# A change to a kernel

A Trainium2 kernel in raw Bass. Each change is traced through the code before it is run; then its result is given, and at the end why.

## The inputs

From the reference program:

~~~python
D_MODEL = 2048
BATCH = 1
SEQ = 256
DEPTH = 2
N_MIXERS = 2
PLE_DIM = 256
D_FF = ((8 * D_MODEL // 3 + 255) // 256) * 256
EPS = 1e-6
GM_WIDTH = D_MODEL
GM_CHUNK = 128
GM_HEAD_DIM = 128
GM_HEADS = GM_WIDTH // GM_HEAD_DIM
S5_WIDTH = D_MODEL
S5_GROUP = 16
S5_GROUPS = S5_WIDTH // S5_GROUP
S5_STATE = 64
DT_MIN = 1e-3
DT_MAX = 1e-1
N_A = (DEPTH + 1) // 2
N_B = DEPTH // 2
kernel_name = "hybrid_gmlp_s5_interleaved_trunk"
~~~

The reference program's inputs, by name, type and shape:

~~~text
x: float32 [1, 256, 2048]
p: float32 [2, 1, 256, 256]
norm_mix: float32 [2, 2048]
norm_ffn: float32 [2, 2048]
norm_ple: float32 [2, 2048]
norm_final: float32 [2048]
gm_w_in: float32 [1, 2048, 4096]
gm_ln_g: float32 [1, 2048]
gm_ln_b: float32 [1, 2048]
gm_w_s: float32 [1, 16, 128, 128]
gm_b_s: float32 [1, 16, 128]
gm_w_out: float32 [1, 2048, 2048]
s5_w_in: float32 [1, 2048, 2048]
s5_a_re: float32 [1, 128, 64]
s5_a_im: float32 [1, 128, 64]
s5_log_dt: float32 [1, 128]
s5_b_re: float32 [1, 128, 64, 16]
s5_b_im: float32 [1, 128, 64, 16]
s5_c_re: float32 [1, 128, 16, 64]
s5_c_im: float32 [1, 128, 16, 64]
s5_d: float32 [1, 2048]
s5_w_out: float32 [1, 2048, 4096]
ffn_w1: float32 [2, 2048, 5632]
ffn_w3: float32 [2, 2048, 5632]
ffn_w2: float32 [2, 5632, 2048]
ple_w_gate: float32 [2, 2048, 2048]
ple_w_proj: float32 [2, 256, 2048]
~~~

## The kernel

This version passes the check below. Parts that the changes do not touch are left out, as marked.

~~~python
import math
from contextlib import ExitStack
import concourse.bass as bass
from concourse import mybir
F32 = mybir.dt.float32
F32R = mybir.dt.float32r
I32 = mybir.dt.int32
ACT = mybir.ActivationFunctionType
ALU = mybir.AluOpType
AX = mybir.AxisListType
P = 128
TOK = 256
D = 2048
KB = D // P
DFF = 5632
NW = 512
QB = NW // P
NT = D // NW
# ... lines 19 to 24 left out
GROUPS = 128
CH = 16
ST = 64
T = 8
NC = TOK // T
PAIRS = GROUPS // 2
QP = 4
GB = 8
DUOS = KB // 2
DP = 2 * QP
STAGES = [("v", NT, 8), ("us", NT, 8), ("out0", NT, 8),
# ... lines 36 to 54 left out
def start(stage, n=0):
    return INDEX[stage, n, 0]
def end(stage, n):
    return INDEX[stage, n, DEPTH_OF[stage] - 1] + 1
def odd_up(stage, n):
    return stage[:2] == "up" and n % 2 == 1
def taken_by_dve(stage, n):
    return stage[:2] in ("dn",) or stage == "out0" or odd_up(stage, n)
COLUMNS = sorted(((end(s, n), s, n) for s, cols, _ in STAGES for n in range(cols)))
ACT_COUNT, Z_COUNT, X_COUNT = {}, {}, {}
for _, s_, n_ in COLUMNS:
    if not taken_by_dve(s_, n_):
        ACT_COUNT[s_, n_] = len(ACT_COUNT) + 1
    if s_ in ("us", "gate0", "gate1") or odd_up(s_, n_) or (s_ == "out1" and n_ % 2):
        Z_COUNT[s_, n_] = len(Z_COUNT) + 1
    if s_ in ("out0", "gate0", "gate1") or s_[:2] == "dn" or (s_ == "out1" and n_ % 2):
        X_COUNT[s_, n_] = len(X_COUNT) + 1
BANKS, OWNER = {}, {}
for s_, n_, j_ in ORDER:
    if j_ == 0:
        if (s_, n_) == ("out1", 2):
            BANKS[s_, n_] = 6
        else:
            c_ = len(OWNER)
            BANKS[s_, n_] = 2 * (c_ % 2)
            OWNER[c_] = (s_, n_)
TURN_OF = {key: c for c, key in OWNER.items()}
QUADS = [("x", n, n, 4 * n, 0, None, 4 + 2 * (n % 2)) for n in range(NT)]
def quads(stage, cols, block, row, after):
    for i, n in enumerate(cols):
        last = i == len(cols) - 1 and stage[:2] != "up" or stage == "gate0"
        at = end(stage, n) + (after if last else 6 if row is None else 7)
        QUADS.append((stage, n, i, block + 4 * i, row, at, 4 if last else None))
quads("us", range(NT), 16, None, 2)
quads("out0", range(NT), 0, 2, 1)
# ... lines 90 to 104 left out
OUT_GOES = [QUADS[q][5] for q in MOVED]
COMES_IN = [QUADS[q][5] + 3 for q in MOVED]
def moved_before(stage, n):
    return sum(end(*QUADS[q][0:2]) < end(stage, n) for q in MOVED)
OPERAND = {"v": (0, "x"), "us": (0, "x"), "out0": (16, "us"), "up0a": (0, "out0"), "dn0a": (16, "up0a"),
           "up0b": (0, "out0"), "dn0b": (16, "up0b"), "gate0": (0, "dn0b"), "win": (24, "gate0"), "out1": (0, None),
           "up1a": (24, "out1"), "dn1a": (0, "up1a"), "up1b": (24, "out1"), "dn1b": (0, "up1b"), "gate1": (24, "dn1b")}
RMS = {"v": 0, "us": 0, "up0a": 1, "up0b": 1, "gate0": 2, "win": 3, "up1a": 4, "up1b": 4, "gate1": 5}
# ... lines 113 to 119 stand in the diff
WT_AT = [start("v", 2) + 2, start("v", 2) + 6]
PT1_AT = start("up1a") + 5
LAST = start("gate1", NT - 1)
DEEP = DEPTH_OF["gate1"]
W0 = start("win")
U_AT = [W0 + 8 * n + 9 for n in range(NT)]
INTO_AT = [W0 + 8 * (d // 2) + 16 + d % 2 for d in range(DUOS)]
OUT_AT = [W0 + 8 * (d // 2) + 20 + 2 * (d % 2) for d in range(DUOS - 2)] + [W0 + 44, W0 + 46]
# ... lines 128 to 143 left out
        self.eng, self.sem, self.n = eng, sem, 0
# ... lines 145 to 148 left out
def trunk(nc, x, p, norm_mix, norm_ffn, norm_ple, norm_final, gm_w_in, gm_ln_g, gm_ln_b, gm_w_s, gm_b_s,
# ... lines 150 to 152 left out
    with ctx:
        def sem(name):
            return ctx.enter_context(nc.semaphore(name))
# ... lines 156 to 160 left out
        def place(name, shape, dt=F32, at=None):
            size = 4
            for s in shape[1:]:
                size *= s
            if at is None:
                at = top[0]
                top[0] += (size + 31) // 32 * 32
                assert top[0] <= base + ARENA, name
            return nc.alloc_sbuf_tensor_at(name, shape, dt, offset=at)
# ... lines 170 to 179 left out
        ZT = place("ZT", [P, 4, QB, 2, 32], at=s_at)
        HT = place("HT", [P, 4, QB, 2, 32], at=z_at)
        pt_at = top[0]
        PT = place("PT", [P, 2, 2 * TOK], F32R)
        IDENT = place("IDENT", [P, P])
        VEC = place("VEC", [P, 8, KB])
# ... lines 186 to 190 left out
        RHO = place("RHO", [P, PAIRS])
# ... lines 192 to 196 left out
        MASKC = place("MASKC", [P, CH])
# ... lines 198 to 201 left out
        def f_view(name, shape, off, dt=F32):
            size = 4
            for s in shape[1:]:
                size *= s
            assert off * KBYTE + size <= 48 * KBYTE + 512, name
            return place(name, shape, dt, at=f_at + int(off * KBYTE))
        def op_view(name, shape, off, dt=F32):
            return place(name, shape, dt, at=op_at + int(off * KBYTE))
        WN = op_view("WN", [P, HEADS, P], 32)
        NAT = op_view("NAT", [P, P], 40)
        AN = op_view("AN", [PAIRS, 3, P], 41)
        LDN = op_view("LDN", [PAIRS, 2], 43)
# ... lines 214 to 217 left out
        V = f_view("V", [P, 2, D], 0)
        WT = f_view("WT", [P, HEADS, P], 16)
        LAMA = f_view("LAMA", [P, 2, PAIRS, T], 24)
        LAMD = f_view("LAMD", [P, 2, PAIRS, T], 28)
        PW = f_view("PW", [P, 18, PAIRS], 32)
        LP = f_view("LP", [P, 2, T + 1, PAIRS], 36.5)
        SCR = f_view("SCR", [P, 4, 4, PAIRS], 41.25)
        FAC = f_view("FAC", [P, 2, PAIRS], 46.5)
        TURN = f_view("TURN", [P, 2, PAIRS], 47)
        SA = f_view("SA", [P, 3, PAIRS], 47.5)
# ... lines 228 to 234 stand in the diff
        QT = f_view("QT", [P, QP, 2, CH, T], 16)
        DT = f_view("DT", [P, QP, 2, CH, T], 20)
        QS = f_view("QS", [P, QP * 2, 4, 32], 32)
        TA = f_view("TA", [P, QP, CH, T], 36)
        TB = f_view("TB", [P, QP, CH, T], 38)
        EXPF = f_view("EXPF", [P, T * (CH * T + 1)], 40)
        EXP = EXPF[:, 0:T * CH * T].rearrange("p (j c i) -> p j c i", c=CH, i=T)
        EXPD = EXPF[:, :].rearrange("p (j x) -> p j x", x=CH * T + 1)
        BBAR = f_view("BBAR", [P, 2, QP, CH], 44.125)
        BB = f_view("BB", [P, 2, QP, 2 * CH], 44.625)
        DG = f_view("DG", [P, CH], 45.625)
        BRAW = f_view("BRAW", [P, 2, QP, CH], 46)
        TQ = [f_view(f"TQ{i}", [P, 2, QP, 2, P], 8 * i) for i in range(2)]
        TD = [f_view(f"TD{i}", [P, 2, QP, 2, P], 16 + 8 * i) for i in range(2)] + [op_view("TD2", [P, 2, QP, 2, P], 8)]
        TKK = [f_view(f"TK{i}", [P, 2, GB, P], 32 + 8 * i) for i in range(2)] + [op_view("TK2", [P, 2, GB, P], 16)]
# ... lines 250 to 255 left out
        UT = place("UT", [P, 2, NW // 32, NC], at=pt_at)
        UP = [op_view(f"UP{i}", [P, 2, QB, QP, NC], 24 + 4 * i) for i in range(2)]
        YP = place("YP", [P, 2, T, 2, CH], at=s_at)
        YG = place("YG", [P, 2, T, NC], at=s_at + 2 * KBYTE)
        VAL = f_view("VAL", [P, 2, NW], 0)
        GF = f_view("GF", [P, D], 0)
        ON = f_view("ON", [P, 2, D], 8)
        HIX = op_view("HIX", [P, DEEP, TK * NW], 0, F32R)
        LOX = [op_view("LOX0", [P, 3, TK * NW], 36, F32R), f_view("LOX1", [P, DEEP - 3, TK * NW], 24, F32R)]
        PS = ctx.enter_context(nc.psum_tensor("PS", [P, 8, NW], F32))
        tabq = nc.dram_tensor("tabq", (KB, P, QP * 2 * P), F32).ap()
        tabd = nc.dram_tensor("tabd", (KB, P, QP * 2 * P), F32).ap()
# ... lines 268 to 273 stand in the diff
        hi_ready = sem("hi_ready")
        lo_ready = sem("lo_ready")
        split_used = sem("split_used")
        act_took = sem("act_took")
        z_ready = sem("z_ready")
        x_ready = sem("x_ready")
        turned = sem("turned")
        operand_hi = sem("operand_hi")
        operand_ready = sem("operand_ready")
# ... lines 283 to 303 left out
        p_turned = sem("p_turned")
        wt_done = sem("wt_done")
        wt_ready = sem("wt_ready")
        ln_in = sem("ln_in")
        v_ready = sem("v_ready")
        ln_var = sem("ln_var")
        ln_root = sem("ln_root")
        mixed = sem("mixed")
        angle_ready = sem("angle_ready")
# ... lines 313 to 319 stand in the diff
        b_in = sem("b_in")
        b_used = sem("b_used")
        q_ready = sem("q_ready")
        d_ready = sem("d_ready")
        qs_ready = sem("qs_ready")
        taps_done = sem("taps_done")
        exp_ready = sem("exp_ready")
        own_ready = sem("own_ready")
# ... lines 328 to 360 left out
        def acc(stage, n):
            b = BANKS[stage, n]
            return PS[:, b:b + 2, :]
        def feature_major(bank, h):
            return PS[:, bank + h, :].rearrange("p (k t) -> p k t", t=TOK)
# ... lines 366 to 373 left out
        def weight_of(stage, n, j):
# ... lines 375 to 377 left out
            if stage == "us":
                return gm_w_in[0], 2 * j, NW * n
            if stage == "out0":
# ... lines 381 to 394 left out
        def _(sp):
            done = [0]
            def load():
                t = done[0]
                w, k, col = weight_of(*ORDER[t])
                if t >= RING:
                    sp.wait_ge(lo_ready, t - (RING - 1))
                sp.dma_start(RAW[:, t % RING, :].rearrange("p (k n) -> p k n", k=TK),
                             w.rearrange("(k p) n -> p k n", p=P)[:, k:k + TK, col:col + NW]).then_inc(raw_in[t % RING], 16)
                done[0] += 1
            def move_out(k):
                sp.wait_ge(zt_ready, k + 1)
                sp.dma_start(zd[:, :], ZT[:, :, :, :, :].rearrange("p c m h a -> p (c m h a)")).then_inc(zd_out, 16)
            def move_in(k):
                sp.wait_ge(zd_out, 16 * (k + 1))
                for c in range(4):
                    sp.dma_start(HT[32 * c:32 * c + 32, :, :, :, :].rearrange("p i m h a -> p i (m h a)"),
                                 zd.rearrange("(i b) (c n) -> c b i n", i=4, c=4)[c]).then_inc(ht_in, 16)
            def loads_to(t):
                while done[0] <= min(t, TILES - 1):
                    load()
                    for k in range(len(MOVED)):
                        if done[0] - 1 == OUT_GOES[k]:
                            move_out(k)
                        if done[0] - 1 == COMES_IN[k]:
                            move_in(k)
            def load_x(n):
                sp.dma_start(X[:, :, NW * n:NW * n + NW],
# ... lines 423 to 431 left out
            rows = 2 * KB
            for v in (norm_ffn, norm_ple, norm_final, s5_d):
                v = v.rearrange("(k p) -> k p", p=P) if len(v.shape) == 1 else v.rearrange("l (k p) -> (l k) p", p=P)
                sp.dma_start(NAT[rows:rows + v.shape[0], :], v).then_inc(vec_in, 16)
                rows += v.shape[0]
            loads_to(start("out0") + 7)
            sp.wait_ge(mixed, NT)
            for ri, cw in enumerate((s5_c_re, s5_c_im)):
                sp.dma_start(CN[:, ri, :, :], cw[0].rearrange("(b g) c s -> (g c) b s", g=GB)).then_inc(c_in, 16)
            def load_b(b):
                if b:
                    sp.wait_ge(b_used, b)
                for ri, bw in enumerate((s5_b_re, s5_b_im)):
                    sp.dma_start(BRAW[:, ri, :, :], bw[0].rearrange("(q g) s c -> (g s) q c", g=2)[:, QP * b:QP * b + QP, :]
# ... lines 446 to 451 stand in the diff
                    sp.wait_ge(rot_ready, 1)
                ri, half = i // 2, i % 2
                size = PAIRS // 2 * NC
                sp.dma_start(tabe[ri, :, size * half:size * half + size],
                             ROT[:, ri, PAIRS // 2 * half:PAIRS // 2 * (half + 1), :].rearrange("p q k -> p (q k)")
                             ).then_inc(rot_out, 16)
            for b in range(KB):
                loads_to(BUILD_A[b] + 6)
                if b + 1 < KB:
                    load_b(b + 1)
                loads_to(BUILD_A[b] + 10)
                sp.wait_ge(qs_ready, b + 1)
                for pb in range(4):
                    sp.dma_start(tabq[b].rearrange("(c j) (q s a) -> j q c s a", c=4, s=4, a=32)[:, :, :, pb, :],
                                 QS[32 * pb:32 * pb + 32, :, :, :]).then_inc(q_out, 16)
                sp.wait_ge(d_ready, b + 1)
                sp.dma_start(tabd[b], DT[:, :, :, :, :].rearrange("p q r c j -> p (q r c j)")).then_inc(d_out, 16)
                loads_to(BUILD_B[b] + 11)
                sp.wait_ge(own_ready, b + 1)
                sp.dma_start(tabk[b], EXP[:, :, :, :].rearrange("p j c i -> p (j c i)")).then_inc(k_out, 16)
            loads_to(start("up1a") + 4)
            sp.dma_start(PN[:, :, :], p[1, 0].rearrange("(h p) d -> p h d", p=P)).then_inc(p1_in, 16)
            loads_to(start("gate1") + 4)
            sp.dma_start(GF[:, :], norm_final.unsqueeze(0).to_broadcast([P, D])).then_inc(g_in, 16)
            loads_to(TILES)
            sp.wait_ge(on_s, 1)
            sp.wait_ge(on_v, 1)
            sp.dma_start(out[0, 0:P, :], ON[:, 0, :]).then_inc(out_done, 16)
            sp.wait_ge(on_v, 2)
            sp.dma_start(out[0, P:TOK, D // 2:], ON[:, 1, D // 2:]).then_inc(out_done, 16)
            sp.wait_ge(out_done, 16 * 3)
        @block.gpsimd
        def _(pool):
            step = Chain(pool, pool_chain)
# ... lines 486 to 494 left out
            pool.dma_start(LG[:, 0, :], gm_ln_g[0].unsqueeze(0).to_broadcast([P, D])).then_inc(ln_in, 16)
            pool.dma_start(LG[:, 1, :], gm_ln_b[0].unsqueeze(0).to_broadcast([P, D])).then_inc(ln_in, 16)
# ... lines 497 to 507 left out
            step(G_.tensor_copy(LAMD[:, :, :, T - 1], LP[:, :, 1, :]))
            pair_row = lambda i: RA[:, 0, 4 * i:4 * i + 4, :].rearrange("p a b -> p (a b)")
            step(G_.tensor_copy(ROTP[:, 0, :, :], TURN[:, :, :]))
            for m in range(1, 5):
                re, im = ROTP[:, m - 1, 0, :], ROTP[:, m - 1, 1, :]
                G_.tensor_tensor(pair_row(0), re, re, ALU.mult)
                G_.tensor_tensor(pair_row(1), im, im, ALU.mult)
                step(G_.tensor_tensor(pair_row(2), re, im, ALU.mult))
                G_.tensor_tensor(ROTP[:, m, 0, :], pair_row(0), pair_row(1), ALU.subtract)
                step(G_.tensor_tensor(ROTP[:, m, 1, :], pair_row(2), pair_row(2), ALU.add))
            pool.wait_ge(v_ready, NT)
            G_.memset(ROT[:, 0, :, 0:1], 1.0)
            step(G_.memset(ROT[:, 1, :, 0:1], 0.0))
            size = PAIRS // 2
            for m in range(5):
                n = 1 << m
                for h in range(2):
                    pairs = slice(size * h, size * h + size)
                    old = ROT[:, :, pairs, 0:n]
                    turn = lambda ri: ROTP[:, m, ri, pairs].unsqueeze(1).unsqueeze(3).to_broadcast([P, 2, size, n])
                    G_.tensor_tensor(RA[:, :, :, 0:n], old, turn(0), ALU.mult)
                    step(G_.tensor_tensor(RB[:, :, :, 0:n], old, turn(1), ALU.mult))
                    G_.tensor_tensor(ROT[:, 0, pairs, n:2 * n], RA[:, 0, :, 0:n], RB[:, 1, :, 0:n], ALU.subtract)
                    step(G_.tensor_tensor(ROT[:, 1, pairs, n:2 * n], RA[:, 1, :, 0:n], RB[:, 0, :, 0:n], ALU.add))
            G_.memset(EXP[:, :, :, :], 0.0).then_inc(rot_ready, 1)
            pool.wait_ge(rot_ready, 1)
            small = lambda i: TA[:, i, :, :].rearrange("p c j -> p (c j)")[:, 0:QP * CH].rearrange("p (q c) -> p q c", q=QP)
            shape = [P, QP, CH, T]
            for b in range(KB):
                pairs = slice(QP * b, QP * b + QP)
                fac = lambda ri: FAC[:, ri, pairs].unsqueeze(2).to_broadcast([P, QP, CH])
# ... lines 539 to 545 left out
                step(G_.tensor_tensor(BBAR[:, 1, :, :], small(2), small(3), ALU.add))
                bbar = lambda ri: BBAR[:, ri, :, :].unsqueeze(3).to_broadcast(shape)
                down = lambda ri: LAMD[:, ri, pairs, :].unsqueeze(2).to_broadcast(shape)
# ... lines 549 to 553 left out
                step(G_.tensor_tensor(TB[:, :, :, :], bbar(1), down(1), ALU.mult))
                step(G_.tensor_tensor(QT[:, :, 0, :, :], TA[:, :, :, :], TB[:, :, :, :], ALU.subtract))
                G_.tensor_tensor(TA[:, :, :, :], bbar(0), down(1), ALU.mult)
                step(G_.tensor_tensor(TB[:, :, :, :], bbar(1), down(0), ALU.mult))
                G_.tensor_tensor(QT[:, :, 1, :, :], TA[:, :, :, :], TB[:, :, :, :], ALU.add).then_inc(q_ready, 1)
                pool.wait_ge(q_ready, b + 1)
                if b:
                    pool.wait_ge(taps_done, b)
                    pool.wait_ge(d_out, 16 * b)
# ... lines 563 to 571 stand in the diff
                step(G_.tensor_tensor(DT[:, :, 0, :, :], TA[:, :, :, :], TB[:, :, :, :], ALU.add))
                G_.tensor_tensor(TA[:, :, :, :], c(1), up(0), ALU.mult)
                step(G_.tensor_tensor(TB[:, :, :, :], c(0), up(1), ALU.mult))
                G_.tensor_tensor(DT[:, :, 1, :, :], TA[:, :, :, :], TB[:, :, :, :], ALU.subtract).then_inc(d_ready, 1)
                pool.wait_ge(d_ready, b + 1)
            def decay(d):
                G_.tensor_copy(RT[d % 2][:, :, 1:NC],
                               RHO[:, DP * d:DP * d + DP].unsqueeze(2).to_broadcast([P, DP, NC - 1])).then_inc(rt_ready, 1)
            pool.wait_ge(split_used, end("dn0b", NT - 1))
# ... lines 581 to 603 left out
            pool.wait_ge(q_out, 64 * KB)
            pool.wait_ge(d_out, 16 * KB)
            pool.wait_ge(k_out, 16 * KB)
# ... lines 607 to 620 left out
            for n in range(NT - 1):
                f = slice(NW * n, NW * n + NW)
                pool.wait_ge(x_ready, X_COUNT["gate1", n])
                G_.tensor_tensor(ON[:, :, f], X[:, :, f], GF[:, f].unsqueeze(1).to_broadcast([P, 2, NW]), ALU.mult).then_inc(xg_ready, 1)
        @block.scalar
        def _(act):
            A_ = nc.scalar
            done = [0]
            def section():
# ... lines 630 to 636 left out
                A_.activation(hi_of(t), RAW[:, t % RING, :], ACT.Copy).then_inc(hi_ready, 1)
            def until(t):
                while done[0] < t + RING - 1:
                    section()
            def high(q):
# ... lines 642 to 644 left out
                for h in range(2):
                    if bank is not None:
                        act.wait_ge(turned, 2 * BY_PE.index(q) + h + 1)
                    if row is None and bank is None:
                        A_.activation(OP[:, block_:block_ + QB, P * h:P * h + P].rearrange("p m (i a) -> p m i a", a=32),
                                      HT[:, :, :, h, :].rearrange("p i m a -> p m i a"), ACT.Copy).then_inc(operand_hi, 1)
                    elif row is None:
                        A_.activation(OP[:, block_ + 2 * h:block_ + 2 * h + 2, 0:TOK], feature_major(bank, h),
                                      ACT.Copy).then_inc(operand_hi, 1)
                    else:
                        for m in (2 * h, 2 * h + 1):
                            k = 4 * QUADS[q][2] + m
                            if bank is None:
                                last = A_.activation(OP[:, block_ + m, 0:TOK].rearrange("p (h i a) -> p h i a", h=2, a=32),
                                                     HT[:, :, m, :, :].rearrange("p i h a -> p h i a"),
                                                     ACT.Identity, scale=VEC[:, row, k:k + 1])
                            else:
# ... lines 662 to 664 left out
                                last = A_.activation(high_, whole, ACT.Identity, scale=VEC[:, row, k:k + 1])
                        last.then_inc(operand_hi, 1)
            def quad_of(stage, n, hook):
                q = FIRST_Q[stage] + n
                until(QUADS[q][5] + (QUADS[q][6] is not None))
                high(q)
            def take(stage, n, dst, func, scaled=True):
# ... lines 672 to 675 left out
                act.wait_ge(split_used, end(stage, n))
                for th in range(2):
                    if scaled:
                        last = A_.activation(dst(th), acc(stage, n)[:, th, :], func, scale=RC[:, RMS[stage], th:th + 1])
                    else:
                        last = A_.activation(dst(th), acc(stage, n)[:, th, :], func)
# ... lines 682 to 684 left out
            def root(i):
                act.wait_ge(ms_ready, i + 1)
                A_.activation(ROOT[:, :], MS[:, :], ACT.Sqrt, bias=EPSB[:, 0:1]).then_inc(root_ready, 1)
            act.dma_start(NAT[0:2 * KB, :], norm_mix.rearrange("l (k p) -> (l k) p", p=P)).then_inc(mix_in, 16)
            act.wait_ge(vec_turned, 1)
            A_.activation(VEC[:, 0:2, :].rearrange("p v k -> p (v k)"), PS[:, 0, 0:2 * KB], ACT.Copy).then_inc(vec_ready, 1)
# ... lines 691 to 704 left out
            for n in range(NT):
                if n == 1:
                    until(SET_AT + 1)
                    act.wait_ge(set_done, 1)
                    A_.activation(VEC[:, 2:8, :].rearrange("p v k -> p (v k)"), PS[:, 6, 2 * P + 2 * KB:3 * P], ACT.Copy).then_inc(vec_ready, 1)
                    act.wait_ge(vec_ready, 2)
                    A_.activation(SA[:, :, :], PS[:, 6, 0:3 * PAIRS].rearrange("p (v k) -> p v k", v=3), ACT.Copy)
                    A_.activation(BSC[:, :], PS[:, 6, 3 * PAIRS:3 * PAIRS + HEADS], ACT.Copy).then_inc(p_ready, 1)
                    act.wait_ge(p_turned, 1)
                    A_.activation(PT[:, :, 0:TOK], PS[:, 7, :].rearrange("p (k t) -> p k t", t=TOK), ACT.Copy).then_inc(pt_hi, 1)
                if n == 2:
                    for i in range(2):
                        until(WT_AT[i] + 1)
                        act.wait_ge(wt_done, i + 1)
                        A_.activation(WT[:, 8 * i:8 * i + 8, :].rearrange("p (b h) t -> p b (h t)", b=2),
                                      PS[:, 6:8, :], ACT.Copy).then_inc(wt_ready, 1)
                        if i == 0:
                            act.wait_ge(angle_ready, 1)
                            A_.activation(PW[:, 8:10, :], PW[:, 8:10, :], ACT.Sin).then_inc(sine_ready, 1)
                until(end("v", n))
                take("v", n, lambda th: V[:, th, NW * n:NW * n + NW], ACT.Gelu_apprx_tanh)
            for n in range(NT):
                if n == 0:
                    until(end("v", NT - 1) + 1)
                    act.wait_ge(ln_var, 1)
                    A_.activation(LNR[:, :, :], MV[:, :, 1:2], ACT.Sqrt, bias=EPSB[:, 0:1]).then_inc(ln_root, 1)
                else:
                    quad_of("us", n - 1, 1)
# ... lines 733 to 754 stand in the diff
                until(BUILD_B[b] + 1)
                act.wait_ge(taps_done, b + 1)
                if b:
                    act.wait_ge(k_out, 16 * b)
                taps = PS[:, 6, 0:P].rearrange("p (c d) -> p c d", d=T)
                for j in range(T):
                    last = A_.activation(EXP[:, j, :, j:T], taps[:, :, 0:T - j], ACT.Copy)
                last.then_inc(exp_ready, 1)
            def ups(stage, pairs, first_block=None):
                for i in range(pairs):
                    if i:
                        quad_of(stage, i - 1, 1)
                    until(end(stage, 2 * i))
# ... lines 768 to 772 left out
                quad_of(stage, pairs - 1, 1)
            def downs(stage, i):
                for n in range(NT):
                    quad_of(stage, n, 1)
                until(end(stage, NT - 1) + 4)
                root(i)
            def gates(stage, i):
                for n in range(NT):
                    until(end(stage, n))
                    take(stage, n, in_s, ACT.Sigmoid)
                    if n == NT - 1:
                        until(end(stage, n) + 2)
                        root(i)
                        act.wait_ge(root_ready, i + 1)
                        for h in range(2):
                            act.dma_start(rootd[h].unsqueeze(1), ROOT[:, h:h + 1]).then_inc(root_out, 16)
                    quad_of(stage, n, 2)
# ... lines 790 to 793 left out
            tables(KB - 1)
            downs("dn0b", 2)
            gates("gate0", 3)
            until(end("gate0", NT - 1) + 5)
# ... lines 798 to 807 left out
            def spread_u(n):
# ... lines 809 to 811 left out
                for i in range(4):
                    act.dma_start(UP[n % 2][i:P:4, :, :, :, :].rearrange("p g m q k -> p g (m q k)"),
                                  ud.rearrange("(i g c) (h n) -> i (c h) g n", g=2, c=CH, h=2)[i]).then_inc(up_in, 16)
            def take_y(d):
# ... lines 816 to 818 left out
                for g in range(2):
                    last = A_.activation(YP[:, :, :, g, :].rearrange("p b i c -> p b c i"),
                                         PS[:, OUT_BANK[d] + g, 0:2 * P].rearrange("p (b c i) -> p b c i", b=2, i=T),
                                         ACT.Gelu_apprx_tanh)
                last.then_inc(yp_ready, 1)
            def y_high(d):
                act.wait_ge(yg_ready, d + 1)
                A_.activation(OP[:, 2 * d:2 * d + 2, 0:TOK].rearrange("p b (k i) -> p b k i", i=T),
                              YG[:, :, :, :].rearrange("p b i k -> p b k i"), ACT.Copy).then_inc(y_hi, 1)
            for g in range(5, 62):
                until(W0 + g)
                for n in range(NT):
                    if W0 + g == end("win", n):
                        if n:
                            act.wait_ge(ut_ready, n)
                        take("win", n, in_z, ACT.Copy)
# ... lines 835 to 843 left out
                if W0 + g == end("out1", 0):
                    act.wait_ge(in_done, DUOS)
                    take("out1", 0, lambda th: VAL[:, th, :], ACT.Copy, scaled=False)
                if W0 + g == end("out1", 1):
                    take("out1", 1, in_s, ACT.Sigmoid, scaled=False)
                if W0 + g == end("out1", 2):
                    act.wait_ge(z_ready, Z_COUNT["out1", 1])
                    take("out1", 2, lambda th: VAL[:, th, :], ACT.Copy, scaled=False)
            quad_of("out1", 0, 2)
            for n in range(1, NT):
                if n > 1:
                    until(end("out1", 2 * n))
                    take("out1", 2 * n, lambda th: VAL[:, th, :], ACT.Copy, scaled=False)
                until(end("out1", 2 * n + 1))
                take("out1", 2 * n + 1, in_s, ACT.Sigmoid, scaled=False)
                quad_of("out1", n, 2)
            until(end("out1", 2 * NT - 1) + 5)
# ... lines 861 to 863 left out
            A_.activation(PT[:, :, 0:TOK], PS[:, 7, :].rearrange("p (k t) -> p k t", t=TOK), ACT.Copy).then_inc(pt_hi, 1)
# ... lines 865 to 871 left out
            for th in range(2):
                act.wait_ge(half_done, th + 1)
                A_.activation(S[:, th, :], acc("gate1", NT - 1)[:, th, :], ACT.Sigmoid, scale=RC[:, 5, th:th + 1]).then_inc(half_s, 1)
                act.wait_ge(ms_ready, 7 + th)
                A_.activation(ROOT[:, th:th + 1], MS[:, th:th + 1], ACT.Sqrt, bias=EPSB[:, 0:1]).then_inc(root_ready, 1)
# ... lines 877 to 880 left out
                A_.activation(ON[:, th, f], ON[:, th, f], ACT.Copy, scale=RC[:, 6, th:th + 1]).then_inc(on_s, 1)
# ... lines 882 to 884 left out
        def _(dve):
            step = Chain(dve, dve_chain)
# ... lines 887 to 895 left out
            def until(t):
                while done[0] < t + RING - 1:
                    section()
            def low(q):
                stage, n, _, block_, row, _, bank = QUADS[q]
                for h in range(2):
# ... lines 902 to 912 left out
                    else:
                        for m in (2 * h, 2 * h + 1):
                            k = 4 * QUADS[q][2] + m
                            b = block_ + m
                            if bank is None:
                                for th in range(2):
                                    last = V_.scalar_tensor_tensor(
# ... lines 920 to 923 left out
                            else:
# ... lines 925 to 928 left out
                                last = V_.scalar_tensor_tensor(low_, whole, VEC[:, row, k:k + 1], high_, ALU.mult, ALU.subtract)
                        last.then_inc(operand_ready, 1)
            def quad_of(stage, n, hook):
                q = FIRST_Q[stage] + n
                until(QUADS[q][5] + (2 if QUADS[q][6] is not None else 0))
                low(q)
# ... lines 935 to 941 left out
            def move_z(stage, n):
                if (stage, n) in MOVED_OF:
                    dve.wait_ge(z_ready, Z_COUNT[stage, n])
# ... lines 945 to 964 left out
            for i in range(4):
                r = slice(32 * i, 32 * i + 32)
                last = V_.tensor_tensor(IDENT[r, r], IOTA[r, 1, :], IOTA[r, 2, :], ALU.is_equal)
# ... lines 968 to 989 left out
            V_.tensor_copy(AN[:, 2, :].rearrange("q (g s) -> q g s", g=2),
                           LDN[:, :].unsqueeze(2).to_broadcast([PAIRS, 2, ST])).then_inc(ldt_spread, 1)
# ... lines 992 to 1012 left out
            W = lambda i: PW[:, i, :]
# ... lines 1014 to 1056 left out
            sn, cm1, im, re, r1 = W(2), W(3), W(4), W(5), W(6)
# ... lines 1058 to 1062 left out
            tt(im, r1, sn, ALU.mult)
# ... lines 1064 to 1070 left out
            ts(LP[:, 1, 1, :], im, 1.0, 0.0, ALU.mult, ALU.add)
# ... lines 1072 to 1075 left out
            step(V_.reciprocal(W(7), W(7)))
            tt(W(8), re, a_re, ALU.mult)
            tt(W(9), im, a_im, ALU.mult)
# ... lines 1079 to 1081 left out
            tt(W(8), im, a_re, ALU.mult)
# ... lines 1083 to 1096 left out
            for n in (1, 2, 4):
                pause()
                last = lambda ri: LP[:, ri, n:n + 1, :].to_broadcast([P, n, PAIRS])
# ... lines 1100 to 1107 left out
            pause_until(end("v", NT - 1) + 1)
# ... lines 1109 to 1113 left out
            step(V_.reciprocal(LNR[:, :, :], LNR[:, :, :]))
            dve.wait_ge(ln_var, 1)
            dve.wait_ge(ln_in, 32)
            def normalise(n):
                until(NORM_AT[n])
                f = slice(NW * n, NW * n + NW)
                for th in range(2):
                    last = V_.scalar_tensor_tensor(V[:, th, f], V[:, th, f], MV[:, th, 0:1], LG[:, 0, f], ALU.subtract, ALU.mult)
                step(last)
                for th in range(2):
                    last = V_.scalar_tensor_tensor(V[:, th, f], V[:, th, f], LNR[:, th, :], LG[:, 1, f], ALU.mult, ALU.add)
# ... lines 1125 to 1127 left out
            for n in range(NT):
                if n == 1:
                    normalise(2)
                if n:
                    quad_of("us", n - 1, 1)
                if n == 1:
                    normalise(3)
                until(end("us", n))
                dve.wait_ge(act_took, ACT_COUNT["us", n])
                dve.wait_ge(mixed, n + 1)
                free_z("us", n)
                for th in range(2):
                    for m in range(QB):
                        h = QB * n + m
                        c = slice(P * m, P * m + P)
                        last = V_.scalar_tensor_tensor(Z[:, th, c], PS[:, 6 + th, c], BSC[:, h:h + 1], S[:, th, c],
                                                       ALU.add, ALU.mult)
                last.then_inc(z_ready, 1)
                move_z("us", n)
            quad_of("us", NT - 1, 1)
            def add_acc(stage, n):
                until(end(stage, n))
# ... lines 1150 to 1155 stand in the diff
                        own(block)
                    add_acc(stage, n)
                    section()
                    dve.wait_ge(x_ready, X_COUNT[stage, n])
# ... lines 1160 to 1165 stand in the diff
            residuals("out0", 1)
            def ups(stage, pairs, first_block=None):
                i_rms = RMS[stage]
                dve.wait_ge(rc_ready, i_rms + 1)
                for i in range(pairs):
                    if i:
                        quad_of(stage, i - 1, 1)
                    n = 2 * i + 1
                    if first_block is not None:
                        own(first_block + i)
                    until(end(stage, n))
                    dve.wait_ge(act_took, ACT_COUNT[stage, n - 1])
                    dve.wait_ge(split_used, end(stage, n))
                    free_z(stage, n)
                    for th in range(2):
                        last = V_.scalar_tensor_tensor(Z[:, th, :], acc(stage, n)[:, th, :], RC[:, i_rms, th:th + 1], S[:, th, :],
                                                       ALU.mult, ALU.mult)
                    last.then_inc(z_ready, 1)
                    move_z(stage, n)
                quad_of(stage, pairs - 1, 1)
            def gated(stage, n, other):
                dve.wait_ge(act_took, ACT_COUNT[stage, n])
                free_z(stage, n)
                V_.tensor_tensor(Z[:, :, :], S[:, :, :], other, ALU.mult).then_inc(z_ready, 1)
                dve.wait_ge(z_ready, Z_COUNT[stage, n])
# ... lines 1191 to 1197 left out
            def gates(stage):
                for n in range(NT):
                    until(end(stage, n))
                    gated(stage, n, PS[:, 6:8, :])
                    if n == NT - 1:
                        moments()
                    quad_of(stage, n, 2)
# ... lines 1205 to 1211 left out
            def own(b):
# ... lines 1213 to 1215 left out
                step(V_.tensor_scalar(DG[:, :], MASKC[:, :], VEC[:, 7, b:b + 1], None, ALU.mult))
                here = EXPD[:, :, 0:T * (CH - 1) + 1:T]
                V_.tensor_tensor(here, here, DG[:, :].unsqueeze(1).to_broadcast([P, T, CH]), ALU.add).then_inc(own_ready, 1)
# ... lines 1219 to 1223 left out
            residuals("dn0b", 2, KB - 1)
# ... lines 1225 to 1230 left out
            def scan(d):
                flat = lambda x_: x_.rearrange("p q k -> p (q k)")
                cos, sin = flat(TE[d % 2][:, 0, :, :]), flat(TE[d % 2][:, 1, :, :])
                both = lambda x_: x_.unsqueeze(1).to_broadcast([P, 2, DP * NC])
                inc = PS[:, 4 + d % 2, :].rearrange("p (r n) -> p r n", r=2)
# ... lines 1236 to 1241 left out
                step(V_.tensor_tensor(CV[:, 1, :], CA[:, 1, :], CB[:, 0, :], ALU.subtract))
                dve.wait_ge(rt_ready, d + 1)
                for ri in range(2):
                    last = V_.tensor_tensor_scan(CB[:, ri, :], flat(RT[d % 2][:, :, :]), CV[:, ri, :], 0.0, ALU.mult, ALU.add)
# ... lines 1246 to 1248 left out
                step(V_.tensor_tensor(CA[:, :, :], CB[:, :, :], both(sin), ALU.mult))
                if d >= 2:
                    dve.wait_ge(out_of, d - 1)
                part = lambda x_, ri: x_[:, ri, :].rearrange("p (q k) -> p q k", k=NC)[:, :, 0:NC - 1]
# ... lines 1253 to 1302 left out
            for n in range(NT - 1):
                until(end("gate1", n) + (3 if n == NT - 2 else 0))
                gated("gate1", n, PS[:, 6:8, :])
            until(TILES)
            f = slice(3 * NW, D)
            for th in range(2):
                dve.wait_ge(half_s, th + 1)
                step(V_.tensor_tensor(Z[:, th, :], S[:, th, :], PS[:, 6 + th, :], ALU.mult))
                step(V_.tensor_tensor(X[:, th, f], X[:, th, f], Z[:, th, :], ALU.add))
                step(V_.bn_stats(STAT[:, th, 6 * NT - 6:6 * NT], X[:, th, f]))
                step(V_.bn_aggr(MV[:, th, :], STAT[:, th, :]))
# ... lines 1314 to 1323 left out
        def _(pe):
            T_ = nc.tensor
            def tile(t, dst, block_, first, last_one):
                slot = t % RING
                pe.wait_ge(hi_ready, t + 1)
                for kk in range(TK):
                    f = slice(NW * kk, NW * kk + NW)
                    for part in range(2):
                        for th in range(2):
                            x_part = OP_of(block_ + kk)[:, TOK * part + P * th:TOK * part + P * th + P]
                            T_.matmul(dst[:, th, :], x_part, WHI[:, slot, f], start=first and kk == 0 and part == 0, stop=False)
                pe.wait_ge(lo_ready, t + 1)
                for kk in range(TK):
                    f = slice(NW * kk, NW * kk + NW)
                    for th in range(2):
                        hi = OP_of(block_ + kk)[:, P * th:P * th + P]
                        last = T_.matmul(dst[:, th, :], hi, WLO[:, slot, f], start=False, stop=last_one and kk == TK - 1)
# ... lines 1341 to 1343 left out
            def turn(q):
# ... lines 1345 to 1349 left out
                else:
# ... lines 1351 to 1353 left out
                    if row is None:
                        pe.wait_ge(z_ready, Z_COUNT[stage, n])
                    else:
                        pe.wait_ge(x_ready, X_COUNT[stage, n])
                for m in range(QB):
                    for th in range(2):
                        src = Z[:, th, P * m:P * m + P] if row is None else X[:, th, NW * i + P * m:NW * i + P * m + P]
                        at = TOK * (m % 2) + P * th
                        last = T_.transpose(PS[:, bank + m // 2, at:at + P], src, IDENT[:, :])
# ... lines 1363 to 1368 left out
            def free(stage, n):
# ... lines 1370 to 1375 left out
                elif odd_up(s, m):
                    pe.wait_ge(z_ready, Z_COUNT[s, m])
                else:
                    pe.wait_ge(x_ready, X_COUNT[s, m])
            def set_up():
# ... lines 1381 to 1383 left out
                for i in range(3):
                    T_.transpose(PS[:, 6, PAIRS * i:PAIRS * i + PAIRS], AN[:, i, :], IDENT[0:PAIRS, 0:PAIRS])
                pe.wait_ge(vec_in, 16 * 4)
                T_.transpose(PS[:, 6, 2 * P:3 * P], NAT[:, :], IDENT[:, :])
                T_.transpose(PS[:, 6, 3 * PAIRS:3 * PAIRS + HEADS], BS[:, :], IDENT[0:HEADS, 0:HEADS]).then_inc(set_done, 1)
            def turn_p(layer):
# ... lines 1390 to 1392 left out
                for f in range(2):
                    for th in range(2):
                        at = TOK * f + P * th
                        last = T_.transpose(PS[:, 7, at:at + P], PN[:, th, P * f:P * f + P], IDENT[:, :])
                last.then_inc(p_turned, 1)
            def turn_ws(i):
# ... lines 1399 to 1404 left out
                for h in range(8):
                    last = T_.transpose(PS[:, 6 + h // 4, P * (h % 4):P * (h % 4) + P], WN[:, 8 * i + h, :], IDENT[:, :])
                last.then_inc(wt_done, 1)
            def mix(n):
                pe.wait_ge(v_ready, n + 1)
                if n == 0:
                    pe.wait_ge(wt_ready, 2)
                else:
                    pe.wait_ge(z_ready, Z_COUNT["us", n - 1])
                for th in range(2):
                    for m in range(QB):
# ... lines 1416 to 1441 stand in the diff
                                         DT[:, k, ri, :, :].rearrange("p c j -> p (c j)"), start=(ri == 0), stop=(ri == 1),
                                         skip_group_check=True)
                last.then_inc(taps_done, 1)
            def hooks(t):
                if t in AFTER:
                    turn(AFTER[t])
            def column(stage, n, other=None):
                depth = DEPTH_OF[stage]
                block_, source = OPERAND[stage]
                free(stage, n)
                for j in range(depth):
                    t = INDEX[stage, n, j]
                    if stage[:4] == "gate":
                        if j == PROJ_AT:
                            layer = int(stage[4])
                            pe.wait_ge(pt_ready, layer + 1)
                            if n:
                                pe.wait_ge(z_ready, Z_COUNT[stage, n - 1])
                            tile(t, PS[:, 6:8, :], 100, True, True)
# ... lines 1461 to 1472 left out
            for _ in range(12):
                T_.transpose(PS[:, 3, 0:P], IDENT[:, :], IDENT[:, :])
            pe.wait_ge(mix_in, 16)
            T_.transpose(PS[:, 0, 0:2 * KB], NAT[0:2 * KB, :], IDENT[0:2 * KB, 0:2 * KB]).then_inc(vec_turned, 1)
# ... lines 1477 to 1481 left out
            column("v", 0, prologue)
            def first_layer(t):
                if t == SET_AT:
                    set_up()
                    turn_p(0)
                for i in range(2):
                    if t == WT_AT[i]:
                        turn_ws(i)
# ... lines 1490 to 1498 stand in the diff
                for n in range(NT):
                    column(stage, n, first_layer)
            def build(t):
                for b in range(KB):
                    if t == BUILD_B[b]:
                        taps(b)
            for stage, cols in (("up0a", 2 * FA), ("dn0a", NT), ("up0b", 2 * FB), ("dn0b", NT)):
                for n in range(cols):
                    column(stage, n, build)
            pe.wait_ge(exp_ready, KB)
            for n in range(NT):
                column("gate0", n)
            def into_states(d):
# ... lines 1512 to 1516 left out
                for bl in range(2):
                    for q in range(QP):
                        for ri in range(2):
                            for g in range(2):
                                at = DP * NC * ri + NC * (QP * bl + q)
                                last = T_.matmul(PS[ST * g:ST * g + ST, 4 + i, at:at + NC], TQ[i][:, bl, q, ri, ST * g:ST * g + ST],
                                                 UP[n % 2][:, g, 2 * i + bl, q, :], start=True, stop=True)
                last.then_inc(in_done, 1)
            def out_of_states(d):
# ... lines 1526 to 1533 left out
                for bl in range(2):
                    f = slice(P * bl, P * bl + P)
                    for g in range(2):
                        for q in range(QP):
                            T_.matmul(PS[NC * q:NC * q + NC, bank + g, f], UP[n % 2][:, g, 2 * i + bl, q, :],
                                      TKK[tab][:, bl, 2 * q + g, :], start=(bl == 0), stop=False, skip_group_check=True)
                for bl in range(2):
                    f = slice(P * bl, P * bl + P)
                    for ri in range(2):
                        for q in range(QP):
                            for g in range(2):
                                half = slice(ST * g, ST * g + ST)
                                last = T_.matmul(PS[NC * q:NC * q + NC, bank + g, f], SD[i][half, ri, QP * bl + q, :],
                                                 TD[tab][half, bl, q, ri, :], start=False, stop=(ri == 1), skip_group_check=True)
# ... lines 1548 to 1579 left out
            for th in range(2):
                for j in range(DEEP):
                    t = LAST + j
                    if j == PROJ_AT and th == 0:
                        pe.wait_ge(z_ready, Z_COUNT["gate1", NT - 2])
# ... lines 1585 to 1587 left out
                    dst = PS[:, 6 + th, :] if j == PROJ_AT else acc("gate1", NT - 1)[:, th, :]
                    for kk in range(TK):
# ... lines 1590 to 1593 left out
                        T_.matmul(dst, hi, hi_of(t)[:, f], start=begin, stop=False)
                        T_.matmul(dst, hi, lo_of(t)[:, f], start=False, stop=False)
                        last = T_.matmul(dst, lo, hi_of(t)[:, f], start=False, stop=finish)
# ... lines 1597 to 1600 left out
def kernel(**inputs):
# ... lines 1602 to 1606 left out
    for name in INPUTS:
        a = np.ascontiguousarray(inputs[name])
        arrays[f"in_{name}"] = a
        args.append(nc.dram_tensor(f"in_{name}", a.shape, mybir.dt.from_np(a.dtype), kind="ExternalInput").ap())
# ... lines 1611 to 1613 left out
~~~

## The check

Each version is built for the chip and then run in the instruction-level simulator with its race detector on. The run must end, and the outputs must be finite and agree with the reference within bounds. A version can fail by a data race, a semaphore race, a deadlock, NaN or inf, wrong values, a read of memory that it has not written, or a refusal by the build. The simulator fills memory that was never written with NaN and refuses most reads of bytes that still belong to an earlier tile.

## Change 1, to the kernel above

~~~diff
--- before.py
+++ after.py
@@ -113,7 +113,7 @@
 BUILD_A = [start("up0a", 2 * b) + 9 for b in range(FA)] + [start("dn0a", n) + 5 for n in range(NT)]
 BUILD_A += [start("up0b", 2 * b) + 9 for b in range(FB)] + [start("dn0b") + 5]
 BUILD_B = [t + 3 for t in BUILD_A]
-CT_AT = [start("out0") + 12 + 4 * r for r in range(4)]
+CT_AT = start("out0") + 11
 MIX_AT = [start("us", n) + 6 for n in range(NT)]
 NORM_AT = [start("us", 0) + 1, start("us", 0) + 4, start("us", 1), start("us", 1) + 4]
 SET_AT = start("v", 1) + 2
@@ -228,7 +228,8 @@
         PI = f_view("PI", [P, PAIRS], 48.25, I32)
         ROT = op_view("ROT", [P, 2, PAIRS, NC], 64)
         CN = f_view("CN", [P, 2, KB, ST], 0)
-        CT = f_view("CT", [P, 2, PAIRS, CH], 8)
+        CX = f_view("CX", [P, 2, 2, 2, KB, CH], 8)
+        CT = f_view("CT", [P, QP, 2, KB, CH], 0)
         RA = f_view("RA", [P, 2, PAIRS // 2, NC // 2], 32)
         RB = f_view("RB", [P, 2, PAIRS // 2, NC // 2], 36)
         ROTP = f_view("ROTP", [P, 5, 2, PAIRS], 42)
@@ -268,6 +269,7 @@
         tabk = nc.dram_tensor("tabk", (KB, P, T * P), F32).ap()
         tabe = nc.dram_tensor("tabe", (2, P, PAIRS * NC), F32).ap()
         ud = nc.dram_tensor("ud", (P, 2 * NW), F32).ap()
+        cd = nc.dram_tensor("cd", (P, 4, 2 * KB * CH), F32).ap()
         rootd = nc.dram_tensor("rootd", (2, P), F32).ap()
         zd = nc.dram_tensor("zd", (P, 2 * NW), F32).ap()
         raw_in = [sem(f"raw_in{s}") for s in range(RING)]
@@ -313,7 +315,8 @@
         sine_ready = sem("sine_ready")
         params_ready = sem("params_ready")
         c_in = sem("c_in")
-        ct_done = sem("ct_done")
+        cx_ready = sem("cx_ready")
+        cd_out = sem("cd_out")
         ct_ready = sem("ct_ready")
         rot_ready = sem("rot_ready")
         rot_out = sem("rot_out")
@@ -446,6 +449,14 @@
                                  ).then_inc(b_in, 16)
             loads_to(start("out0") + 12)
             load_b(0)
+            loads_to(CT_AT + 8)
+            sp.wait_ge(cx_ready, 1)
+            sp.dma_start(cd[:, :, :], CX[:, :, :, :, :, :].rearrange("p g s r b c -> p (g s) (r b c)")).then_inc(cd_out, 16)
+            loads_to(CT_AT + 11)
+            sp.wait_ge(cd_out, 16)
+            for i in range(4):
+                sp.dma_start(CT[32 * i:32 * i + 32, :, :, :, :].rearrange("p q r b c -> p q (r b c)"),
+                             cd.rearrange("(q s) i n -> i s q n", q=QP)[i]).then_inc(ct_ready, 16)
             for i in range(4):
                 loads_to(start("up0a") + 8 + 2 * i)
                 if i == 0:
@@ -563,9 +574,9 @@
                 G_.tensor_tensor(BB[:, :, :, :].rearrange("p r q (g c) -> p (r q) g c", g=2),
                                  BBAR[:, :, :, :].rearrange("p r q c -> p (r q) c").unsqueeze(2).to_broadcast([P, 2 * QP, 2, CH]),
                                  HALF[:, :].unsqueeze(1).unsqueeze(3).to_broadcast([P, 2 * QP, 2, CH]), ALU.mult)
-                if b % 4 == 0:
-                    pool.wait_ge(ct_ready, b // 4 + 1)
-                c = lambda ri: CT[:, ri, pairs, :].unsqueeze(3).to_broadcast(shape)
+                if b == 0:
+                    pool.wait_ge(ct_ready, 64)
+                c = lambda ri: CT[:, :, ri, b, :].unsqueeze(3).to_broadcast(shape)
                 up = lambda ri: LAMA[:, ri, pairs, :].unsqueeze(2).to_broadcast(shape)
                 G_.tensor_tensor(TA[:, :, :, :], c(0), up(0), ALU.mult)
                 step(G_.tensor_tensor(TB[:, :, :, :], c(1), up(1), ALU.mult))
@@ -733,22 +744,8 @@
                 until(end("us", n))
                 take("us", n, in_s, ACT.Gelu_apprx_tanh)
             quad_of("us", NT - 1, 1)
-            def turn_c(r):
-                until(CT_AT[r] + 1)
-                act.wait_ge(ct_done, r + 1)
-                for ri in range(2):
-                    last = A_.activation(CT[:, ri, 4 * QP * r:4 * QP * (r + 1), :].rearrange("p q c -> p (q c)"),
-                                         PS[:, 6, 256 * ri:256 * ri + 256], ACT.Copy, scale=(-1.0 if ri else 1.0))
-                last.then_inc(ct_ready, 1)
-            turned_c = 0
-            for n in range(1, NT + 1):
-                while turned_c < 4 and CT_AT[turned_c] <= end("out0", n - 1) + 1:
-                    turn_c(turned_c)
-                    turned_c += 1
-                quad_of("out0", n - 1, 1)
-            while turned_c < 4:
-                turn_c(turned_c)
-                turned_c += 1
+            for n in range(NT):
+                quad_of("out0", n, 1)
             until(end("out0", NT - 1) + 4)
             root(1)
             def tables(b):
@@ -1150,6 +1147,15 @@
                 dve.wait_ge(split_used, end(stage, n))
                 xq = X[:, :, NW * n:NW * n + NW]
                 V_.tensor_tensor(xq, xq, acc(stage, n), ALU.add).then_inc(x_ready, 1)
+            def turn_c():
+                until(CT_AT)
+                dve.wait_ge(c_in, 32)
+                for s_ in range(2):
+                    last = V_.transpose(CX[:, :, s_, :, :, :].rearrange("p g r b c -> p (r b) g c"),
+                                        CN[:, :, :, 32 * s_:32 * s_ + 32].rearrange("p r b x -> p (r b) x"))
+                step(last)
+                im = CX[:, :, :, 1, :, :].rearrange("p g s b c -> p (g s) (b c)")
+                V_.tensor_scalar(im, im, -1.0, None, ALU.mult).then_inc(cx_ready, 1)
             def residuals(stage, i, block=None):
                 for n in range(NT):
                     if n == 0 and block is not None:
@@ -1160,6 +1166,8 @@
                     move_x(stage, n, n)
                     stats(n, X)
                     quad_of(stage, n, 1)
+                    if stage == "out0" and n == 0:
+                        turn_c()
                 moments()
                 until(end(stage, NT - 1) + 6)
                 reciprocal(i)
@@ -1416,26 +1424,10 @@
                         h = QB * n + m
                         last = T_.matmul(PS[:, 6 + th, P * m:P * m + P], WT[:, h, :], V[:, th, P * h:P * h + P], start=True, stop=True)
                 last.then_inc(mixed, 1)
-            def turn_c(r):
-                if r == 0:
-                    pe.wait_ge(c_in, 32)
-                    pe.wait_ge(z_ready, Z_COUNT["us", NT - 1])
-                else:
-                    pe.wait_ge(ct_ready, r)
-                for ri in range(2):
-                    for i in range(4):
-                        for g in range(2):
-                            at = 4 * QP * CH * ri + QP * CH * i
-                            last = T_.matmul(PS[ST * g:ST * g + ST, 6, at:at + QP * CH], CN[:, ri, 4 * r + i, :],
-                                             IDENT[:, :].rearrange("p (q g c) -> p q g c", g=2, c=CH)[:, :, g, :],
-                                             start=True, stop=True)
-                last.then_inc(ct_done, 1)
             def taps(b):
                 pe.wait_ge(d_ready, b + 1)
                 if b:
                     pe.wait_ge(exp_ready, b)
-                else:
-                    pe.wait_ge(ct_ready, 4)
                 for ri in range(2):
                     for k in range(QP):
                         last = T_.matmul(PS[32 * k:32 * k + 32, 6, 0:P], BB[:, ri, k, :],
@@ -1490,9 +1482,6 @@
                 for n in range(NT):
                     if t == MIX_AT[n]:
                         mix(n)
-                for r in range(4):
-                    if t == CT_AT[r]:
-                        turn_c(r)
             for n in range(1, NT):
                 column("v", n, first_layer)
             for stage in ("us", "out0"):
~~~

### Trace

1. The hunks in order.
- `CT_AT` changes from a list of four to the integer `start("out0") + 11`.
- `CX` appears at f offset 8 and `CT` moves to offset 0 with a new shape.
- DRAM `cd` is added. `ct_done` goes; `cx_ready` and `cd_out` come.
- SP gains the CX→cd and cd→CT transfers, with `ct_ready` counted by DMA.
- GpSimd waits for `ct_ready` 64 once and indexes CT as `[:, :, ri, b, :]`.
- ScalarE loses `turn_c`. VectorE gains one, run after quad 0 of out0.
- PE loses `turn_c` (bank 6) and the `ct_ready` wait in `taps(0)`.

2. Space. `CN` is 2·16·64·4 = 8192 bytes at 0. `CX` is 2·2·2·16·16·4 = 8192 at 8 KiB. The new `CT` is 4·2·16·16·4 = 8192 at 0, exactly over CN. All lie within the 16 KiB of the dead `V`, so no sum grows.

3. Values, first leg. CN is loaded as `"(b g) c s -> (g c) b s"`, so partition 16·g8 + c holds C[8b+g8, c, s]. A VectorE transpose works in 32×32 blocks, as the Trainium skill states on the VectorE page. Partition block i covers g8 = 2i and 2i+1. For each (r, b), the input is 32 partitions by 32 values x of s, and the output is partition 32i+x with free order (g, c). Hence CX[32i+x, g, s_, r, b, c] = C[8b+2i+g, c, 32·s_+x]. The output AP has (r b) with stride 16 and count 32 (r stride 256 = 16·16, mergeable), g with stride 1024, and c with stride 1. The input (r b) has stride 64, and r = 1024 = 16·64 merges too. Both are within three free dimensions.

4. Is the unequal grouping a build refusal? Input is [128,32,32], output [128,32,2,16]: 1024 elements per partition each, both fp32 and in SBUF. The page gives no rule on equal ranks for the two operands, and the existing transposes are in left-out lines. This remains the largest unknown, without a line against it.

5. Values, second leg. `cd` is (128, 4, 512), matched by `"p (g s) (r b c)"`. The CT load for i reads cd row 32q+x, slot i, where i = 2g+s_. So CT[32i+x, q, r, b, c] = C[8b+2q+g, c, 32·s_+x]. Partition 32i+x equals 64g+32·s_+x = 64g+s, and the group 8b+2q+g is pair 4b+q, half g. The removed matmul wrote partitions `ST * g` and pair `4*QP*r + ...`, read as pairs 4b..4b+3. For b = 0, 7 and 15, q = 0..3 gives pairs 0..3, 28..31 and 60..63. These agree.

6. Sign. The old ScalarE copy scaled ri = 1 by -1. Now `im = CX[:, :, :, 1, :, :]` merges (g s), strides 1024 and 512, to four rows of step 512 with 256 contiguous elements, multiplied by -1.0 in place. Before it, `step(last)` orders the transposes. The first transpose precedes `last` on VectorE's strict FIFO. The read-after-write on one engine is therefore closed by a semaphore, not by the DRAIN.

7. GpSimd shape: `CT[:, :, ri, b, :]` is [128,4,16], unsqueezed and broadcast to [128,4,16,8]. It fits `TA`. SBUF only, which is legal there.

8. Does CT overwrite CN while it is read? CN is read only by the two transposes. `cx_ready` follows them, SP waits `cx_ready` 1, sends CX to cd, waits `cd_out` 16, then issues the CT loads. The wait on 16 also orders the DRAM read after the write. Nothing rests on SP queue order.

9. Is CX written over a live V? V is read by PE's `mix`. SP waits `mixed` NT before loading CN, and VectorE waits `c_in` 32, which is both CN DMAs complete. Ordered.

10. Counts. `ct_ready` receives four DMAs of 16, and the only wait is the full 64. `cd_out` has one producer and one wait at 16. The old ScalarE increments and the old waits of `r`, `b // 4 + 1` and 4 are all removed. No partial value is awaited.

11. Does the new CT at 0 live too long? It is read until b = 15, while CN used to die in out0. Overlays there are TQ0, VAL and GF. The TQ tables come from tabq, complete only after all builds (`pool.wait_ge(q_out, 64 * KB)`); the printed d_out wait also follows every CT read through `d_ready`. VAL and GF come later still. TQ1 over CX is ordered through `ct_ready` too. The TQ load lines are left out.

12. Removed PE waits. Old `turn_c(0)` waited `Z_COUNT["us", NT - 1]`, protecting bank 6 from VectorE's read of the mix. Now `taps(0)` is the next writer there. Its `d_ready` 1 comes after GpSimd's `ct_ready` 64, after SP's `cx_ready`, after VectorE's us work. PE also meets that z count itself when it turns the last us quad (bank 4). The `ct_ready` 4 wait guarded ScalarE's bank read, which is gone. Closed.

13. Deadlock? VectorE runs `quad_of("out0", 0, 1)` first: at = end + 7 = out0+15, so `until(CT_AT)` does nothing more. Sections then reach tile out0+13+RING. Before blocking on `cx_ready`, SP has loaded through CT_AT+8 = out0+19, including COMES_IN at out0+18, so quad 0 can get its HT data. Tile out0+13+RING is within out0+19 for RING up to 6. RING is in a left-out line; the code gives no sign that it is larger.

14. Load out0+19 needs `lo_ready` out0+20-RING, and VectorE has done out0+14+RING by then, enough for RING 3 or more. VectorE waits nothing from SP in `turn_c` but `c_in`, sent earlier. It continues after `cx_ready`, so SP reaches out0+22, waits `cd_out` and loads CT.

15. GpSimd: `rot_ready` is incremented before its `ct_ready` wait, and SP's wait for `rot_ready` comes after the CT loads. SP needs nothing from build 0 before sending CT. `load_b(0)` is sent earlier without a wait. No cycle.

16. ScalarE's plain loop runs the same four quads in the same order. `until` inside `quad_of` covers the sections that the removed `until(CT_AT[r] + 1)` advanced.

17. Weighing. Mapping, sign, counts and lifetimes all close. The riskiest new access is the CT load over CN, closed by `sp.wait_ge(cx_ready, 1)`. The residue is the builder's treatment of the differently grouped transpose and the unseen RING. The forecast is a pass.

Verdict before the run: it passes the check (chance of passing: 79 in 100).

### Result

The version passed the check. It also gave the right result on a Trainium2 chip.

## Why change 1 passed

A near version deadlocked:

~~~text
DeadlockException: Deadlock detected!
simulate(): machine quiescent with 62 timeline(s) still parked — deadlock:
  core 0 I-10468: parked on SemWait { wait: SyncWait { sync_type: semaphore, id: 104, ant_name: Some("hi_ready"), wait_mode: sem_ge_imm, wait_value: Some(83), wait_reg: None }, receive_overhead_ns: 29 }
  core 0 I-1048
~~~

From that version to this one:

~~~diff
--- before.py
+++ after.py
@@ -450,8 +450,8 @@
             loads_to(start("out0") + 12)
             load_b(0)
-            loads_to(CT_AT + 6)
+            loads_to(CT_AT + 8)
             sp.wait_ge(cx_ready, 1)
             sp.dma_start(cd[:, :, :], CX[:, :, :, :, :, :].rearrange("p g s r b c -> p (g s) (r b c)")).then_inc(cd_out, 16)
-            loads_to(CT_AT + 9)
+            loads_to(CT_AT + 11)
             sp.wait_ge(cd_out, 16)
             for i in range(4):
@@ -1167,5 +1167,5 @@
                     stats(n, X)
                     quad_of(stage, n, 1)
-                    if stage == "out0" and n == 1:
+                    if stage == "out0" and n == 0:
                         turn_c()
                 moments()
~~~

The easiest break was a cycle between SP and VectorE. SP stops on `sp.wait_ge(cx_ready, 1)`, and VectorE reaches `turn_c()` only after a quad that needs SP's loads and transfers.

Quad 0 of `out0` has `at` = end + 7 = `start("out0")` + 15, and `COMES_IN` adds 3, giving +18. Here `loads_to(CT_AT + 8)` reaches +19, so `move_in` for that quad is issued before SP blocks, and `n == 0` asks for no later quad.

The near version stopped at `CT_AT + 6`, which is +17, and turned C after quad 1, whose `COMES_IN` is +26. Quad 0's return and tile +18 stayed unissued behind a `cx_ready` that needed both quads.

The message fits: `hi_ready` 83 is `t + 1` for tile 82. With 32 tiles each for `v` and `us`, `out0` likely starts at 64, so tile 82 is +18, the first tile not loaded. The parked instruction is likely PE's `pe.wait_ge(hi_ready, t + 1)`; the message does not name its engine.

By the code, `n == 1` with +19 would also stop, since 26 exceeds 19 (not run). The rule comes from the code; the message confirms it.

The trace in hindsight. The forecast was right. Step 13 decided it: +15, +18 and +19 recount correctly, and its RING bound of 6 follows from +13 + RING ≤ +19. Step 14's bound of 3 also recounts. 

Steps 13 and 14 rested on the left-out RING and `MOVED`; step 6 relied on the left-out `Chain`, and step 11 on left-out TQ loads. The pass settles that the builder takes the differently grouped transpose of step 4, that the values of steps 3 to 7 are right, and that RING admits this order. The chip run agrees on the result.

To carry over. When a DMA queue that also streams tiles gains a wait on an engine's result, count the last tile and the last transfer that engine needs before it signals, and check that the queue issues both ahead of the wait.
